# MoE entry: second early expert slot, reshuffled SBUF places for the expert loop, and a shortened tail from the output product to the router logits

A Trainium2 kernel in raw Bass, reviewed for correctness before it was run.

## The reference

~~~python
import jax, jax.numpy as jnp
from jax import lax
import numpy as np
D_MODEL = 1024
BATCH = 1
SEQ = 512
DEPTH = 2
CHUNK = 64
EPS = 1e-6
NEG = -1e30
A_HEADS = 8
A_KV_HEADS = 2
A_HEAD_DIM = 64
A_WINDOW = 128
A_WIN_CHUNKS = A_WINDOW // CHUNK
A_Q_W = A_HEADS * A_HEAD_DIM
A_KV_W = A_KV_HEADS * A_HEAD_DIM
B_HEADS = 8
B_Q_RANK = 384
B_KV_RANK = 256
B_NOPE_DIM = 64
B_ROPE_DIM = 32
B_V_DIM = 64
B_OUT_W = B_HEADS * B_V_DIM
ROPE_THETA = 10000.0
Q_BLOCK = 128
IN_W = A_Q_W + 2 * A_KV_W + B_Q_RANK + B_KV_RANK + B_ROPE_DIM
N_GROUPS = 8
EXPERTS_PER_GROUP = 8
N_EXPERTS = N_GROUPS * EXPERTS_PER_GROUP
TOP_K = 2
D_EXPERT = 256
MOE_BLOCK = 128
kernel_name = "hybrid_swa_mla_hmoe_trunk"
def rmsnorm(x, g):
    xf = x.astype(jnp.float32)
    y = xf * lax.rsqrt(jnp.mean(xf * xf, axis=-1, keepdims=True) + EPS)
    return (y * g.astype(jnp.float32)).astype(x.dtype)
def alibi_slopes(n_heads):
    return jnp.exp2(-8.0 * jnp.arange(1, n_heads + 1, dtype=jnp.float32) / n_heads)
def apply_rope(x, cos, sin):
    x1, x2 = jnp.split(x.astype(jnp.float32), 2, axis=-1)
    return jnp.concatenate([x1 * cos - x2 * sin, x1 * sin + x2 * cos], axis=-1).astype(x.dtype)
def swa_sink_attention(q, k, v, pos, sinks):
    B, S, H, hd = q.shape
    NC = S // CHUNK
    R = H // A_KV_HEADS
    KW = A_WIN_CHUNKS * CHUNK
    qc = q.reshape(B, NC, CHUNK, A_KV_HEADS, R, hd)
    def band(t):
        tc = t.reshape((B, NC, CHUNK) + t.shape[2:])
        parts = []
        for w in range(A_WIN_CHUNKS - 1, 0, -1):
            pad = [(0, 0), (w, 0)] + [(0, 0)] * (tc.ndim - 2)
            parts.append(jnp.pad(tc, pad)[:, :NC])
        parts.append(tc)
        return jnp.concatenate(parts, axis=2)
    kb, vb, pk = band(k), band(v), band(pos)
    s = jnp.einsum('bcqgrd,bckgd->bcgrqk', qc, kb).astype(jnp.float32) * (hd ** -0.5)
    src_chunk = jnp.arange(NC)[:, None] - (A_WIN_CHUNKS - 1) + jnp.arange(KW)[None, :] // CHUNK
    valid = src_chunk >= 0
    pq = pos.reshape(B, NC, CHUNK)
    dist = jnp.abs(pq[:, :, :, None] - pk[:, :, None, :]).astype(jnp.float32)
    slopes = alibi_slopes(H).reshape(A_KV_HEADS, R)
    s = s - slopes[None, None, :, :, None, None] * dist[:, :, None, None, :, :]
    s = jnp.where(valid[None, :, None, None, None, :], s, NEG)
    sink = sinks.astype(jnp.float32).reshape(A_KV_HEADS, R)[None, None, :, :, None, None]
    m = jnp.maximum(jnp.max(s, axis=-1, keepdims=True), sink)
    p = jnp.exp(s - m)
    p = p / (jnp.sum(p, axis=-1, keepdims=True) + jnp.exp(sink - m))
    o = jnp.einsum('bcgrqk,bckgd->bcqgrd', p.astype(v.dtype), vb)
    return o.reshape(B, S, H * hd)
def mla_attention(qn, qr, kn, kr, v):
    B, S, H, _ = qn.shape
    NB = S // Q_BLOCK
    scale = (B_NOPE_DIM + B_ROPE_DIM) ** -0.5
    key_chunk = jnp.arange(S) // CHUNK
    def block(args):
        i, qn_b, qr_b = args
        s = jnp.einsum('bqhd,bkhd->bhqk', qn_b, kn) + jnp.einsum('bqhd,bkd->bhqk', qr_b, kr)
        s = s.astype(jnp.float32) * scale
        q_chunk = (i * Q_BLOCK + jnp.arange(Q_BLOCK)) // CHUNK
        s = jnp.where(key_chunk[None, :] <= q_chunk[:, None], s, NEG)
        p = jax.nn.softmax(s, axis=-1)
        return jnp.einsum('bhqk,bkhd->bqhd', p.astype(v.dtype), v)
    qn_blocks = jnp.moveaxis(qn.reshape(B, NB, Q_BLOCK, H, B_NOPE_DIM), 1, 0)
    qr_blocks = jnp.moveaxis(qr.reshape(B, NB, Q_BLOCK, H, B_ROPE_DIM), 1, 0)
    o = lax.map(block, (jnp.arange(NB), qn_blocks, qr_blocks))
    return jnp.moveaxis(o, 0, 1).reshape(B, S, H * B_V_DIM)
def hierarchical_moe(x, w_group, b_group, w_er, b_er, w1, w3, w2):
    B, S, D = x.shape
    xt = x.reshape(-1, D)
    N = xt.shape[0]
    g_logits = (xt @ w_group + b_group).astype(jnp.float32)
    g_prob = jax.nn.softmax(g_logits, axis=-1)
    grp = jnp.argmax(g_logits, axis=-1)
    p_grp = jnp.take_along_axis(g_prob, grp[:, None], axis=-1)
    e_logits = (xt @ w_er + b_er).astype(jnp.float32).reshape(N, N_GROUPS, EXPERTS_PER_GROUP)
    e_logits = jnp.take_along_axis(e_logits, grp[:, None, None], axis=1)[:, 0]
    top_val, top_idx = lax.top_k(e_logits, TOP_K)
    comb = jax.nn.softmax(top_val, axis=-1) * p_grp
    expert_id = grp[:, None] * EXPERTS_PER_GROUP + top_idx
    A = N * TOP_K
    e_flat = expert_id.reshape(-1)
    tok = jnp.repeat(jnp.arange(N), TOP_K)
    wt = comb.reshape(-1)
    order = jnp.argsort(e_flat)
    e_s, tok_s, wt_s = e_flat[order], tok[order], wt[order]
    counts = jnp.zeros((N_EXPERTS,), jnp.int32).at[e_flat].add(1)
    start = jnp.cumsum(counts) - counts
    padded = (counts + MOE_BLOCK - 1) // MOE_BLOCK * MOE_BLOCK
    pend = jnp.cumsum(padded)
    pstart = pend - padded
    dest = pstart[e_s] + (jnp.arange(A) - start[e_s])
    n_blocks = -(-A // MOE_BLOCK) + N_EXPERTS
    cap = n_blocks * MOE_BLOCK
    xbuf = jnp.zeros((cap, D), x.dtype).at[dest].set(xt[tok_s])
    blk_expert = jnp.minimum(jnp.searchsorted(pend, jnp.arange(n_blocks) * MOE_BLOCK, side='right'), N_EXPERTS - 1)
    def run(args):
        e, xb = args
        h = jax.nn.silu(xb @ w1[e]) * (xb @ w3[e])
        return h @ w2[e]
    ybuf = lax.map(run, (blk_expert, xbuf.reshape(n_blocks, MOE_BLOCK, D))).reshape(cap, D)
    y = jax.ops.segment_sum(ybuf[dest] * wt_s[:, None].astype(x.dtype), tok_s, num_segments=N)
    return y.reshape(B, S, D)
def setup_inputs(seed: int = 0) -> dict:
    key = jax.random.key(seed)
    ks = jax.random.split(key, 32)
    f32 = jnp.float32
    def nrm(k, shape, fan_in):
        return jax.random.normal(k, shape, f32) * (fan_in ** -0.5)
    def gain(k, shape):
        return 1.0 + 0.01 * jax.random.normal(k, shape, f32)
    L, D = DEPTH, D_MODEL
    offset = jax.random.randint(ks[1], (BATCH, 1), 0, 4096, dtype=jnp.int32)
    positions = offset + jnp.arange(SEQ, dtype=jnp.int32)[None, :]
    return {
        "x": jax.random.normal(ks[0], (BATCH, SEQ, D), f32),
        "positions": positions,
        "norm_mix": gain(ks[2], (L, D)),
        "w_in": nrm(ks[3], (L, D, IN_W), D),
        "sinks": 0.5 * jax.random.normal(ks[4], (L, A_HEADS), f32),
        "q_norm": gain(ks[5], (L, B_Q_RANK)),
        "w_qb": nrm(ks[6], (L, B_Q_RANK, B_HEADS * (B_NOPE_DIM + B_ROPE_DIM)), B_Q_RANK),
        "kv_norm": gain(ks[7], (L, B_KV_RANK)),
        "w_kvb": nrm(ks[8], (L, B_KV_RANK, B_HEADS * (B_NOPE_DIM + B_V_DIM)), B_KV_RANK),
        "w_gate": nrm(ks[9], (L, D, 2 * D), D),
        "b_gate": 0.01 * jax.random.normal(ks[10], (L, 2 * D), f32),
        "w_oa": nrm(ks[11], (L, A_Q_W, D), A_Q_W),
        "w_ob": nrm(ks[12], (L, B_OUT_W, D), B_OUT_W),
        "w_out": nrm(ks[13], (L, D, D), D),
        "norm_ffn": gain(ks[14], (L, D)),
        "w_group": nrm(ks[15], (L, D, N_GROUPS), D),
        "b_group": 0.01 * jax.random.normal(ks[16], (L, N_GROUPS), f32),
        "w_er": nrm(ks[17], (L, D, N_EXPERTS), D),
        "b_er": 0.01 * jax.random.normal(ks[18], (L, N_EXPERTS), f32),
        "w1": nrm(ks[19], (L, N_EXPERTS, D, D_EXPERT), D),
        "w3": nrm(ks[20], (L, N_EXPERTS, D, D_EXPERT), D),
        "w2": nrm(ks[21], (L, N_EXPERTS, D_EXPERT, D), D_EXPERT),
        "norm_final": gain(ks[22], (D,)),
    }
def reference(x, positions, norm_mix, w_in, sinks, q_norm, w_qb, kv_norm, w_kvb, w_gate, b_gate,
              w_oa, w_ob, w_out, norm_ffn, w_group, b_group, w_er, b_er, w1, w3, w2, norm_final):
    B, S, D = x.shape
    splits = [int(v) for v in np.cumsum([A_Q_W, A_KV_W, A_KV_W, B_Q_RANK, B_KV_RANK])]
    half = B_ROPE_DIM // 2
    inv_freq = ROPE_THETA ** (-jnp.arange(half, dtype=jnp.float32) / half)
    ang = positions.astype(jnp.float32)[..., None] * inv_freq
    cos, sin = jnp.cos(ang), jnp.sin(ang)
    for l in range(DEPTH):
        h = rmsnorm(x, norm_mix[l])
        z = h @ w_in[l]
        aq, ak, av, bq, bkv, bkr = jnp.split(z, splits, axis=-1)
        oa = swa_sink_attention(aq.reshape(B, S, A_HEADS, A_HEAD_DIM),
                                ak.reshape(B, S, A_KV_HEADS, A_HEAD_DIM),
                                av.reshape(B, S, A_KV_HEADS, A_HEAD_DIM),
                                positions, sinks[l])
        qb = (rmsnorm(bq, q_norm[l]) @ w_qb[l]).reshape(B, S, B_HEADS, B_NOPE_DIM + B_ROPE_DIM)
        qn, qr = qb[..., :B_NOPE_DIM], qb[..., B_NOPE_DIM:]
        qr = apply_rope(qr, cos[:, :, None, :], sin[:, :, None, :])
        kvb = (rmsnorm(bkv, kv_norm[l]) @ w_kvb[l]).reshape(B, S, B_HEADS, B_NOPE_DIM + B_V_DIM)
        kn, vb = kvb[..., :B_NOPE_DIM], kvb[..., B_NOPE_DIM:]
        kr = apply_rope(bkr, cos, sin)
        ob = mla_attention(qn, qr, kn, kr, vb)
        gates = jax.nn.sigmoid(h @ w_gate[l] + b_gate[l])
        ga, gb = gates[..., :D], gates[..., D:]
        mix = ga * (oa @ w_oa[l]) + gb * (ob @ w_ob[l])
        x = x + mix @ w_out[l]
        h = rmsnorm(x, norm_ffn[l])
        x = x + hierarchical_moe(h, w_group[l], b_group[l], w_er[l], b_er[l], w1[l], w3[l], w2[l])
    return rmsnorm(x, norm_final)
_drawn_inputs = setup_inputs
def setup_inputs(seed=0):
    import zlib
    import numpy as np
    out = dict(_drawn_inputs(seed))
    spreads = {}
    factors = {'norm_mix': 3.96,
     'sinks': 25.92,
     'q_norm': 8.0,
     'kv_norm': 5.06,
     'b_gate': 8.0,
     'norm_final': 31.902,
     'b_group': 2.719,
     'b_er': 3.174}
    for name, (base, spread) in spreads.items():
        noise = np.random.default_rng([zlib.crc32(name.encode()), seed]).standard_normal(out[name].shape)
        drawn = base * np.exp(spread * noise) if base else spread * noise
        out[name] = __import__('jax').numpy.asarray(drawn.astype(out[name].dtype))
    for name, factor in factors.items():
        out[name] = (out[name] * factor).astype(out[name].dtype)
    return out
~~~

## The kernel before

This version passed the check below.

Parts that the change does not touch are left out, as marked.

~~~python
from contextlib import ExitStack
import numpy as np
import concourse.bass as bass
from concourse import mybir
F32 = mybir.dt.float32
F32R = mybir.dt.float32r
BF16 = mybir.dt.bfloat16
I32 = mybir.dt.int32
ALU = mybir.AluOpType
ACT = mybir.ActivationFunctionType
AX = mybir.AxisListType.X
P = 128
CHUNK = 64
A_KV, A_DIM = 2, 64
ROPE_THETA = 10000.0
EPS = 1e-6
BIG = 1e33
NEG = -1e30
UNIT = 2048
CAP, QUAD = 32, 4
KB = 1024
def hybrid_trunk(nc, x, positions, norm_mix, w_in, sinks, q_norm, w_qb, kv_norm, w_kvb, w_gate, b_gate,
                 w_oa, w_ob, w_out, norm_ffn, w_group, b_group, w_er, b_er, w1, w3, w2, norm_final, out):
    L, D, IN_W = w_in.shape
    T = x.shape[1]
    NT, KD = T // P, D // P
    AH = sinks.shape[1]
    AQ = AH * A_DIM
    QR, KVR = w_qb.shape[1], w_kvb.shape[1]
    HEADS = AH
    ROPE = IN_W - AQ - 2 * A_KV * A_DIM - QR - KVR
    HALF = ROPE // 2
    QD = w_qb.shape[2] // HEADS
    NOPE = QD - ROPE
    VD = w_kvb.shape[2] // HEADS - NOPE
    NG = w_group.shape[2]
    NE = w_er.shape[2] // NG
    FE = w1.shape[3]
    KQ, KKV = QR // P, KVR // P
    KC = KQ + KKV
    assert 4 < KC <= 8
    ZC = IN_W - AQ - A_KV * A_DIM
    ZQ, ZKV, ZKR = A_KV * A_DIM, A_KV * A_DIM + QR, A_KV * A_DIM + QR + KVR
    KO = AQ // P
    B_SCALE = float(QD) ** -0.5
    A_SCALE = float(A_DIM) ** -0.5
    slopes = [float(np.float32(2.0) ** np.float32(-8.0 * (h + 1) / AH)) for h in range(AH)]
    NR = NG + NG * NE
    NEX = NG * NE
    NQ, QU = NEX // QUAD, 3 * QUAD
    NENT = 2 * T // CAP
    NOQ = NENT // QUAD
    PAUSE = NQ // 2 - 1
    assert QUAD * CAP == P and NE % QUAD == 0
    xres = nc.dram_tensor("xres", (T, D), F32, kind="Internal").ap()
    masks = nc.dram_tensor("masks", (2, NT, T), F32, kind="Internal").ap()
    def tiles(ap):
        return ap.rearrange("(t p) d -> p t d", p=P)
    NCOL_T = IN_W - ZC
# ... lines 60 to 64 left out
    U_QKV = (U_Z2[1], len(plan))
    plan += [(w_gate, 0, KD, c, 2 * P) for c in range(0, 2 * D, 2 * P)]
    U_G = (U_QKV[1], len(plan))
    plan += [(w_oa, k, 2, 0, D) for k in range(0, KO, 2)]
    U_OA = (U_G[1], len(plan))
    plan += [(w_ob, k, 2, 0, D) for k in range(0, KO, 2)]
    U_OB = (U_OA[1], len(plan))
    plan += [(w_out, k, 2, 0, D) for k in range(0, KD, 2)]
    U_OUT = (U_OB[1], len(plan))
    ND = len(plan)
    RL_AT = [0, 1, 2, 9, 10, 11, 9, 10, 13, 12] + [9, 10, 11, 9, 10, 11, 9, 10] + [11, 9, 10, 11, 9, 10, 11, 9]
    HI_AT = [0, 1, 2, 4, 3, 4, 3, 6, 7, 4] + [3, 4, 3, 4, 3, 4, 3, 4] + [3, 4, 3, 4, 3, 4, 3, 4]
    LO_AT = [3, 0, 1] + RL_AT[3:]
    assert len(RL_AT) == len(HI_AT) == ND and U_Z1[1] == 3
    def user_before(at, n):
        return max((k for k in range(n) if at[k] == at[n]), default=None)
    ctx = ExitStack()
    with ctx:
        base = [-(-nc.sbuf_base // 64) * 64]
        def sb(name, shape, dt=F32, at=None):
            size = int(np.prod(shape[1:])) * (2 if dt == BF16 else 4)
            off = base[0] if at is None else place_of(at)
# ... lines 87 to 90 left out
            return nc.alloc_sbuf_tensor_at(name, shape, dt, offset=off)
        def place_of(at):
            at = int(at)
            for lo, hi, start in low_parts:
# ... lines 95 to 97 left out
        def sem(name):
            return ctx.enter_context(nc.semaphore(name))
# ... lines 100 to 175 left out
        sa = sb("sa", [P, 2, 2 * P + 8], F32, 153.25 * KB)
        on = sb("on", [P, 2, HEADS * VD], F32, 155.25 * KB + 64)
        negm, rsum, rden = (sb(n, [P, NT, 2, HEADS], F32, 159.25 * KB + 64 + 256 * i)
                            for i, n in enumerate(("negm", "rsum", "rden")))
        mh = sb("mh", [P, KD, T], F32R, 16 * KB)
        ml = sb("ml", [P, KD, T], F32R, 32 * KB)
        wr = sb("wr", [P, KD, NR], F32, 48 * KB)
        h6x = sb("h6x", [P, NT, D], F32, 84 * KB)
        h6t = sb("h6t", [P, KD, T], F32, 100.25 * KB)
        xt = sb("xt", [P, KD, P], F32, 100.25 * KB)
        turned = [sb(f"turned{i}", [P, NT, P], F32R, (104.25 + 2 * i) * KB) for i in range(2)]
        yh = sb("yh", [P, D], F32R, 108.25 * KB)
        yl = sb("yl", [P, D], F32R, 112.25 * KB)
        place_one = sb("place_one", [P, UNIT], F32, 108.25 * KB)
        scratch = sb("scratch", [P, D], F32, 108.25 * KB)
        osel = sb("osel", [P, NT, QUAD, CAP], F32, 40 * KB)
        lg = sb("lg", [P, NT, NR], F32, 40 * KB)
        slot_w4 = sb("slot_w4", [P, QUAD], F32, 42 * KB)
        slot_w = [sb(f"slot_w{i}", [P, 1], F32, 42 * KB + 32 * (i + 1)) for i in range(2)]
        rk = sb("rk", [P, NT, NEX], F32, 44 * KB)
        wt = sb("wt", [P, NT, NEX], F32, 45 * KB)
        sg = sb("sg", [P, FE], F32, 46 * KB)
        ht = sb("ht", [P, FE // P, P], F32, 47 * KB)
        hot_r = sb("hot_r", [P, NT, NEX], F32R, 47 * KB)
        r_at = [48 * KB]
        def small(name, shape):
            t = sb(name, shape, F32, r_at[0])
            r_at[0] += -(-int(np.prod(shape[1:])) * 4 // 32) * 32
            return t
        gmax = small("gmax", [P, NT])
        geq = small("geq", [P, NT, NG])
        ghot = small("ghot", [P, NT, NG])
# ... lines 208 to 229 left out
        ovf_f = small("ovf_f", [P, NENT + 1])
        assert r_at[0] <= 160.6 * KB
        rl_of = [place_of(k * KB) for k in (116.25, 124.25, 132.25, 140.25, 0, 8, 16, 24, 32)] + rl_at + [place_of(139 * KB), place_of(156.25 * KB)]
        hi_of = [place_of(k * KB) for k in (68, 76, 148.25)] + hi_st + [place_of(k * KB) for k in (40, 131, 147)]
        widths = [UNIT] * (len(rl_of) - 1) + [HEADS * QD]
        raws = [nc.alloc_sbuf_tensor_at(f"raw{i}", [P, c], F32, offset=o) for i, (o, c) in enumerate(zip(rl_of, widths))]
        lows = [nc.alloc_sbuf_tensor_at(f"wl{i}", [P, c], F32R, offset=o) for i, (o, c) in enumerate(zip(rl_of, widths))]
        highs = [nc.alloc_sbuf_tensor_at(f"wh{i}", [P, UNIT], F32R, offset=o) for i, o in enumerate(hi_of)]
        assert max([o + c * 4 for o, c in zip(rl_of, widths)] + [o + UNIT * 4 for o in hi_of]) <= limit
        ring_at = [place_of(k * KB) for k in (0, 8, 68, 76, 148.25, 116.25, 124.25, 132.25, 140.25)] + [
            rl_at[1], rl_at[2], hi_st[0], rl_at[0], hi_st[1]] + [place_of(k * KB) for k in (16, 24, 32)]
        ring_free = [U_G[1]] * 5 + [U_OB[1]] * 4 + [ND - 2, ND - 1, ND - 1] + [ND] * 5
        NRING = len(ring_at)
        NGROUP = 6
        assert NGROUP * QUAD >= NRING + 1 + QUAD
        ring = [nc.alloc_sbuf_tensor_at(f"we{i}", [P, UNIT], F32, offset=o) for i, o in enumerate(ring_at)]
        def last_unit_at(place):
            return max(u for u in range(1, NQ * QU) if (u - 1) % NRING == place)
        rows_more = nc.alloc_sbuf_tensor_at("rows_more", [P, KD, P], F32, offset=ring_at[QU])
        ps = [ctx.enter_context(nc.psum_tensor(f"ps{i}", [P, 512], F32)) for i in range(8)]
        d_names = """hk_done lk_done hi_done lo_done unit_used gmix_in small_in sq1_done v1_done diag_done h1_ps h1h_done
            h1l_done z1_ps z1_ev z2_ps z2_act z2_dve sqz_done v2_done rstd2_done c_ps ch_done cl_done ah_done al_done
            qkv_ps q_copied v_copied kn_copied q_roped k_ready qk_ps qt_ev kt_ev s_ps sink_put negm_done exp_done
            pt_ps pt_act pt_dve pv_done on_done ot_ps oth_done otl_done g_ps g_ev ga_sig gb_sig
            pa_ps pa_mul pb_ps pb_mul mix_done mh_done ml_done pool_in x6_in xo_ps xn_done gain2_in
            sq6_done v6_done rstd6_done h6_gain rows_done xt_ps
            xt_act xt_dve wr_done lg_ps ghot_ready gd_ready gexp_done td_ready texp_done hot_ready rank_ps count_ps weights_made emul_done
            dve_chain""".split()
        m_names = """used_m routed sel_made wc_ps wc_done xg_ps xa_done xb_done sig_done h_done ht_ps ht_done
            wt_ps wt_done half_ps yh_done yl_done cb_ps acc_done m_chain
            o_raw o_chain o_pe o_act o_dve""".split()
        S = {n: sem(n) for n in d_names}
# ... lines 262 to 276 left out
        def q_ready(eng, i):
            if i < NT - 1:
                eng.wait_ge(S["qkv_ps"], 2 * i + 1)
            else:
                eng.wait_ge(S["unit_used"], U_QKV[1] - 1)
        def kv_ready(eng, i):
            if i < NT - 1:
                eng.wait_ge(S["qkv_ps"], 2 * i + 2)
            else:
                eng.wait_ge(S["unit_used"], U_QKV[1])
        def dist_of(t):
            return dist[:, 0:P] if t == 0 else dist[:, (2 * t - 1) * P:(2 * t + 1) * P]
# ... lines 289 to 298 left out
        def landed(n):
            place = rl_place(n)
            return raw_d[place], 32 * (RL_AT[:n].count(place) + 1)
        def units_done(kind, n):
            return S[{"hi": "hi_done", "lo": "lo_done"}[kind]], n + 1 - U_Z1[1]
        def unit_of(q, part, i):
            return q * QU + part * QUAD + i
        def arrived(q, part):
            g = 3 * q + part
            return raw_m[g % NGROUP], 32 * QUAD * (g // NGROUP + 1)
        def unit_at(q, part, i):
            u = unit_of(q, part, i)
            return ring[(u - 1) % NRING] if u else place_one
        LAST_ORDER = [(0, 0), (1, 0), (0, 1), (1, 1), (2, 0), (2, 1), (3, 0), (3, 1)]
        def combined_at(q, t, h):
            return q * 2 * NT + (LAST_ORDER.index((t, h)) if q == NQ - 1 else 2 * t + h)
        def combine_bank(q, t, h):
            return ps[t + NT * h] if q == NQ - 1 else ps[6 + h]
        def rows_done_at(t):
            return max(combined_at(NQ - 1, t, h) for h in range(2)) + 1
        def turned_bank(q):
            return ps[3] if q else ps[6]
        def pieces(n, at, as_loaded=False):
            if n >= U_G[1]:
                return [(None, at[:, 0:cols_of(n)])]
            order = "p (g j d) -> p g j d" if as_loaded else "p (j g d) -> p g j d"
            w, k0, nk, _, cols = plan[n]
# ... lines 326 to 336 left out
        def first_unit(k):
            return next(n for n in range(*U_Z1) if plan[n][1] <= k < plan[n][1] + plan[n][2])
        def first_pieces(k, at, as_loaded=False):
            n = first_unit(k)
            return pieces(n, at, as_loaded)[2 * (k - plan[n][1]):2 * (k - plan[n][1]) + 2]
        def product_ready(eng, signal, m, groups, units):
            if m < groups - 1:
                eng.wait_ge(S[signal], m + 1)
            else:
                eng.wait_ge(S["unit_used"], units[1])
        PE_STEPS = {"xg0": 1, "xg1": 2, "wc": 3, "up": 4, "ht": 5, "wt": 6, "down": 7, "cb": 8}
        ACT_STEPS = {"xa": 1, "sig": 2, "ht": 3, "wt": 4, "yh": 5}
        DVE_STEPS = {"made": 1, "xb": 2, "wc": 3, "h": 4, "yl": 5, "acc": 7}
        PE_ALL, ACT_ALL, DVE_ALL = 7 + 2 * NT, 6, 6 + 2 * NT
# ... lines 351 to 369 left out
        def _(sp):
            for t in range(NT):
                sp.dma_start(xl[:, t, :], tiles(x[0])[:, t]).then_inc(x_in[t], 16)
            def load_dense(l, n):
                w, k0, nk, c0, cols = plan[n]
# ... lines 375 to 388 left out
            for l in range(L):
# ... lines 390 to 398 left out
                def dense(n):
                    before = user_before(RL_AT, n)
                    if before is not None:
                        sp.wait_ge(S["unit_used"], before + 1)
                    elif rl_place(n) == 12:
                        sp.wait_ge(S["unit_used"], U_Z1[1])
                    elif l:
                        sp.wait_ge(S["h1_ps"], 1)
                    load_dense(l, n)
                    if l and n == U_Z1[1] + 2:
                        for t in range(NT):
                            sp.wait_ge(S["acc_done"], rows_done_at(t))
                            sp.dma_start(tiles(xres)[:, t], xl[:, t, :]).then_inc(x_saved, 16)
                def load_expert(dst, got, part, ex):
                    if part < 2:
                        src = (w1, w3)[part][l].rearrange("e (p k) f -> e p (k f)", k=KD)
                    else:
                        src = w2[l].rearrange("e (p k) n -> e p (k n)", p=P)
                    sp.dma_start(dst, src[bass.ds(ex, 1)].rearrange("o p c -> (o p) c")).then_inc(got, 32)
                def expert_unit(u):
                    if u == 0:
                        sp.wait_ge(S["lg_ps"], NT)
                    elif u > NRING:
                        sp.wait_ge(S["used_m"], u - NRING + 1)
                    else:
                        sp.wait_ge(S["unit_used"], ring_free[u - 1])
                    q, part, i = u // QU, u % QU // QUAD, u % QUAD
                    got = raw_last[i] if (q, part) == (NQ - 1, 2) else arrived(q, part)[0]
                    load_expert(unit_at(q, part, i)[:, :], got, part, q * QUAD + i)
                first = list(range(U_Z1[1], U_Z1[1] + 3)) + [U_QKV[1] - 1, U_QKV[1] - 2]
                order = first + [n for n in range(U_Z1[1], ND) if n not in first]
                early = [n for n in order if (user_before(RL_AT, n) or 0) < U_G[1]]
                for n in early:
                    dense(n)
                if l:
                    sp.sem_clear(range(m_sems[0], m_sems[-1] + 1))
                sp.sem_inc(m_go, 1)
                ahead = 0
                for n in [n for n in order if n not in early]:
                    while ring_free[ahead] <= user_before(RL_AT, n):
                        ahead += 1
                        expert_unit(ahead)
                    dense(n)
                for u in [*range(ahead + 1, NRING + 1), 0, *range(NRING + 1, unit_of(PAUSE + 1, 0, 0))]:
                    expert_unit(u)
                def more(j):
                    sp.wait_ge(S["used_m"], unit_of(PAUSE + 1, 0, 0))
                    for part in range(3):
                        for i in range(QUAD):
                            ex = sp.value_load(ovf_i[0:1, bass.ds(j * QUAD + i, 1)], min_val=0, max_val=NEX - 1)
                            load_expert(ring[part * QUAD + i][:, :], S["o_raw"], part, ex)
                    by_pe(sp, j, "down")
                overflow(sp, more)
                for u in range(unit_of(PAUSE + 1, 0, 0), NQ * QU):
                    expert_unit(u)
                if l < L - 1:
                    sp.wait_ge(pool_over, l + 1)
# ... lines 456 to 464 left out
        def _(pool):
# ... lines 466 to 501 left out
            for l in range(L):
# ... lines 503 to 505 left out
                pool.wait_ge(S["h1_ps"], 2 * NT)
                pool.wait_ge(S["unit_used"], U_Z1[1])
                if l:
                    pool.wait_ge(x_saved, l * NT * 16)
# ... lines 510 to 514 left out
                if l:
                    pool.wait_ge(x_saved, l * NT * 16)
                pool.dma_start(xl[:, :, :], tiles(xres if l else x[0])).then_inc(S["x6_in"], 16)
                pool.dma_start(wr[:, :, 0:NG], w_group[l].rearrange("(k p) n -> p k n", p=P)).then_inc(S["pool_in"], 16)
                pool.dma_start(wr[:, :, NG:NR], w_er[l].rearrange("(k p) n -> p k n", p=P)).then_inc(S["pool_in"], 16)
# ... lines 520 to 527 left out
                for t in range(NT):
                    pool.wait_ge(S["xn_done"], 2 * t + 2)
                    nc.gpsimd.tensor_tensor(h6x[:, t, :].rearrange("p (k q) -> p q k", k=KD),
                                            xl[:, t, :].rearrange("p (q k) -> p q k", k=KD),
# ... lines 532 to 536 left out
        def _(act):
            def hi_room(n):
                act.wait_ge(*landed(n))
                before = user_before(HI_AT, n)
                if before is not None:
                    act.wait_ge(S["unit_used"], before + 1)
                if n == U_Z1[0]:
                    act.wait_ge(S["gmix_in"], 16)
# ... lines 545 to 564 left out
            for l in range(L):
# ... lines 566 to 704 left out
                def gate_out(m):
                    if m % 2:
                        act.wait_ge(S["unit_used"], U_G[0] + m // 2 + 1)
                    else:
                        act.wait_ge(S["g_ps"], m // 2 + 1)
# ... lines 710 to 713 left out
                NUN = NT * 2 * HEADS
# ... lines 715 to 760 left out
                for m in range(KD):
                    act.wait_ge(S["mix_done"], m + 1)
                    nc.scalar.activation(mh[:, m, :], ga[:, m, :], ACT.Copy).then_inc(S["mh_done"], 1)
                    if m == 3:
                        split_to(U_OUT[0] + 2)
                split_to(ND)
                act.wait_ge(m_go, l + 1)
                act.sem_inc(went_on, 1)
                nc.scalar.activation(rs2[:, 0, :], rs2[:, 1, :], ACT.Sqrt)
                for t in range(NT):
                    act.wait_ge(S["xn_done"], 2 * t + 2)
                    nc.scalar.activation(h6t[:, :, t * P:(t + 1) * P], xl[:, t, :].rearrange("p (k q) -> p k q", k=KD),
                                         ACT.Square, accum_out=ss[:, t:t + 1]).then_inc(S["sq6_done"], 1)
                    act.wait_ge(S["sq6_done"], t + 1)
                    act.wait_ge(S["xt_ps"], 2 * t + 1)
                    nc.scalar.activation(h6t[:, 0:KD // 2, t * P:(t + 1) * P],
                                         ps[2 * t][:, :].rearrange("p (k q) -> p k q", k=KD // 2), ACT.Copy
                                         ).then_inc(S["xt_act"], 1)
                act.wait_ge(S["v6_done"], 1)
                nc.scalar.activation(rstd[:, :], rs[:, :], ACT.Sqrt).then_inc(S["rstd6_done"], 1)
                act.wait_ge(S["rstd6_done"], 1)
                for t in range(NT):
                    act.wait_ge(S["h6_gain"], t + 1)
                    nc.scalar.activation(h6x[:, t, :], h6x[:, t, :], ACT.Copy, scale=rstd[:, t:t + 1]
                                         ).then_inc(S["rows_done"], 1)
                act.wait_ge(S["gd_ready"], 1)
                nc.scalar.activation(gexp[:, :, :], gdiff[:, :, :], ACT.Exp).then_inc(S["gexp_done"], 1)
                act.wait_ge(S["td_ready"], 1)
                nc.scalar.activation(wd[1][:, :], wd[0][:, :], ACT.Exp).then_inc(S["texp_done"], 1)
                nc.scalar.activation(rs2[:, 0, :], rs2[:, 1, :], ACT.Silu)
                def rows_first(q):
                    act.wait_ge(S["xg_ps"], 2 * q + 1)
                    nc.scalar.activation(xt[:, 0:KD // 2, :].rearrange("p k s -> p (k s)"), ps[0][:, :], ACT.Copy
                                         ).then_inc(S["xa_done"], 1)
                def weights_turned(q):
                    act.wait_ge(S["wt_ps"], q + 1)
                    nc.scalar.activation(turned[q % 2][:, :, :].rearrange("p t s -> p (t s)"), turned_bank(q)[:, :], ACT.Copy
                                         ).then_inc(S["wt_done"], 1)
                def act_quad(q):
                    act.wait_ge(S["used_m"], unit_of(q, 1, 0))
                    if q:
                        act.wait_ge(S["ht_ps"], q)
                    nc.scalar.activation(sg[:, :], ps[2][:, 0:FE], ACT.Silu).then_inc(S["sig_done"], 1)
                    if q == NQ - 1:
                        nc.scalar.activation(rs2[:, 0, :], rs2[:, 1, :], ACT.Sqrt)
                    if q < NQ - 1:
                        rows_first(q + 1)
                    act.wait_ge(S["ht_ps"], q + 1)
# ... lines 809 to 812 left out
                    for c in range(2):
                        if c == 0 and q == NQ - 1:
                            act.wait_ge(S["half_ps"], 1)
                        else:
                            act.wait_ge(S["used_m"], unit_of(q + 1, 0, 0))
                        nc.scalar.activation(yh[:, c * 512:(c + 1) * 512], ps[4 + c][:, :], ACT.Copy
                                             ).then_inc(S["yh_done"], 1)
                def act_more(j):
# ... lines 821 to 823 left out
                    by_pe(act, j, "up")
                    nc.scalar.activation(sg[:, :], ps[2][:, 0:FE], ACT.Silu).then_inc(S["o_act"], 1)
                    by_pe(act, j, "ht")
                    nc.scalar.activation(ht[:, :, :].rearrange("p j s -> p (j s)"), ps[2][:, 0:FE], ACT.Copy
# ... lines 828 to 857 left out
        def _(dve):
            V = nc.vector
# ... lines 860 to 864 left out
            def setup():
# ... lines 866 to 898 left out
                lim = float(np.nextafter(np.float32(np.pi), np.float32(0)))
                V.tensor_scalar(trig[4][:, :, :], r[:, :, :], lim, -lim, ALU.min, ALU.max).then_inc(trig_in, 1)
                seq0(V.tensor_scalar(trig[2][:, :, :], r[:, :, :], float(np.pi / 2), -two_pi, ALU.is_gt, ALU.mult))
                seq0(V.scalar_tensor_tensor(trig[3][:, :, :], r[:, :, :], float(np.pi / 2), trig[2][:, :, :],
                                            ALU.add, ALU.add))
                V.tensor_scalar(trig[5][:, :, :], trig[3][:, :, :], lim, -lim, ALU.min, ALU.max).then_inc(trig_in, 1)
                dve.wait_ge(trig_done, 2)
                dve.wait_ge(zero_st, 16)
# ... lines 907 to 932 left out
            def add_part(q, t, h):
                if q:
                    dve.wait_ge(S["acc_done"], combined_at(q - 1, t, h) + 1)
                else:
                    dve.wait_ge(S["xn_done"], 2 * NT)
                dve.wait_ge(S["cb_ps"], combined_at(q, t, h) + 1)
                cols = slice(h * 512, (h + 1) * 512)
# ... lines 940 to 943 left out
            for l in range(L):
# ... lines 945 to 1091 left out
                NUN = NT * 2 * HEADS
# ... lines 1093 to 1167 left out
                dve.wait_ge(m_go, l + 1)
                dve.sem_inc(went_on, 1)
                dve.wait_ge(S["x6_in"], 16)
                def add_out(i):
                    t, cols = i // 2, slice(i % 2 * 512, (i % 2 + 1) * 512)
                    product_ready(dve, "xo_ps", i, 2 * NT, U_OUT)
                    V.tensor_tensor(xl[:, t, cols], xl[:, t, cols], ps[i][:, :], ALU.add).then_inc(S["xn_done"], 1)
                def turned_out(t):
                    dve.wait_ge(S["xt_ps"], 2 * t + 2)
                    dve.wait_ge(S["sq6_done"], t + 1)
                    V.tensor_copy(h6t[:, KD // 2:KD, t * P:(t + 1) * P],
                                  ps[2 * t + 1][:, :].rearrange("p (k q) -> p k q", k=KD // 2)
                                  ).then_inc(S["xt_dve"], 1)
                add_out(0)
                for t in range(NT):
                    add_out(2 * t + 1)
                    if t < NT - 1:
                        add_out(2 * t + 2)
                    turned_out(t)
                dve.wait_ge(S["sq6_done"], NT)
                inverse_mean(vs[:, :], ss[:, :], rs[:, :], D, "").then_inc(S["v6_done"], 1)
                def bc(ap, n):
# ... lines 1190 to 1199 left out
                for t in range(NT):
                    dve.wait_ge(S["lg_ps"], t + 1)
                    last = V.scalar_tensor_tensor(lg[:, t, :], ps[2 * t][:, 0:NR], rstd[:, t:t + 1], br[:, :],
                                                  ALU.mult, ALU.add)
# ... lines 1204 to 1266 left out
                V.tensor_tensor(all_experts(wt[:, :, :]), in_groups, each_group(cws[:, :, :]), ALU.mult
                                ).then_inc(S["weights_made"], 1)
                dve.wait_ge(S["h6_gain"], NT)
                dve.wait_ge(S["count_ps"], 1)
# ... lines 1271 to 1328 left out
                def dve_quad(q):
                    dve.wait_ge(S["sig_done"], q + 1)
                    dve.wait_ge(S["used_m"], unit_of(q, 2, 0))
                    dve.wait_ge(S["wc_done"], q + 1)
                    V.scalar_tensor_tensor(sg[:, :], sg[:, :], slot_w[q % 2][:, 0:1], ps[3][:, 0:FE], ALU.mult, ALU.mult
# ... lines 1334 to 1441 left out
        def _(pe):
            MM = nc.tensor.matmul
            def mm3(dst, lh, ll, rh, rl, first, last):
                MM(dst, lh, rh, start=first, stop=False)
                MM(dst, lh, rl, start=False, stop=False)
                return MM(dst, ll, rh, start=False, stop=last)
            def stay_awake(n):
                for _ in range(n):
                    MM(ps[1][:, :], upper_r[:, :], upper_r[:, :].rearrange("p (o q) -> p o q", o=1)
# ... lines 1451 to 1453 left out
            for l in range(L):
                if l:
                    pe.wait_ge(d_go, l)
                    pe.sem_inc(went_on, 1)
                def part(n, k, c0, cols):
                    o = (k - plan[n][1]) * plan[n][4] + c0
                    return hi_at(n)[:, o:o + cols], lo_at(n)[:, o:o + cols]
                def columns_product(units, groups, act_h, act_l, signal, cols_of, free=None):
                    first_k, last_k = plan[units[0]][1], plan[units[1] - 1][1] + plan[units[1] - 1][2] - 1
                    for n in range(*units):
                        weights_in(n)
                        ks = range(plan[n][1], plan[n][1] + plan[n][2])
                        for m in range(groups):
# ... lines 1467 to 1471 left out
                            if n == units[1] - 1 and m < groups - 1:
                                last.then_inc(S[signal], 1)
                        last.then_inc(S["unit_used"], 1)
                if l == 0:
                    pe.wait_ge(ident_in, 1)
# ... lines 1477 to 1490 left out
                for k in range(KD):
# ... lines 1492 to 1506 left out
                    if k == plan[n][1] + plan[n][2] - 1:
                        last.then_inc(S["unit_used"], 1)
                def rows_product(units, act_h, act_l, cols, signal, free=None, after=None):
                    first_k, last_k = plan[units[0]][1], plan[units[1] - 1][1] + plan[units[1] - 1][2] - 1
                    for n in range(*units):
                        weights_in(n)
                        for i in range(2 * NT):
# ... lines 1514 to 1521 left out
                            if n == units[1] - 1 and i < 2 * NT - 1:
                                last.then_inc(S[signal], 1)
                                after(i)
                        last.then_inc(S["unit_used"], 1)
                def turn_latents(t):
                    pe.wait_ge(S["z2_act"], t + 1)
# ... lines 1528 to 1542 left out
                for i in range(NT + 1):
                    if i < NT:
# ... lines 1545 to 1557 left out
                        else:
                            last.then_inc(S["unit_used"], 2)
                        if i >= 2:
                            pe.wait_ge(S["kt_ev"], 2 * (i - 1))
                        for two in range(2):
                            for k in range(KKV):
                                wk = [w.rearrange("p (h two d) -> p two h d", two=2, d=NOPE)[:, two]
                                      for w in part(n0 + 2, k, 0, HEADS * 2 * NOPE)]
                                last = mm3(ps[o + 2 + two][:, :], ch[:, KQ + k, tok], cl[:, KQ + k, tok], *wk,
                                           k == 0, k == KKV - 1)
                        last.then_inc(S["qkv_ps" if i < NT - 1 else "unit_used"], 1)
                    if i >= 1:
                        t, o = i - 1, 4 * ((i - 1) % 2)
# ... lines 1571 to 1582 left out
                NUN = NT * 2 * HEADS
# ... lines 1584 to 1609 left out
                def gate_chunk(m, i):
# ... lines 1611 to 1624 left out
                    if i == 3:
                        last.then_inc(S["unit_used" if m % 2 else "g_ps"], 1)
                def out_turned(t, br_, bank):
                    pe.wait_ge(S["on_done"], 4 * t + 4)
# ... lines 1629 to 1688 left out
                def out_part(n, i):
                    t, half = i // 2, i % 2
                    tok = slice(t * P, (t + 1) * P)
                    if n == U_OUT[0]:
                        pe.wait_ge(S["pb_mul"], i + 1)
                    for k in range(plan[n][1], plan[n][1] + plan[n][2]):
                        last = mm3(ps[i][:, :], mh[:, k, tok], ml[:, k, tok], *part(n, k, half * 512, 512),
                                   k == 0, k == KD - 1)
                    return last
                def turn_tile(t):
                    pe.wait_ge(S["xn_done"], 2 * t + 2)
                    for k in range(KD):
                        last = nc.tensor.transpose(ps[2 * t + k // 4][:, k % 4 * P:(k % 4 + 1) * P],
                                                   xl[:, t, k * P:(k + 1) * P], ident[:, :])
                        if k % 4 == 3:
                            last.then_inc(S["xt_ps"], 1)
                def tile_logits(t):
                    pe.wait_ge(S["xt_act"], t + 1)
                    pe.wait_ge(S["xt_dve"], t + 1)
                    for k in range(KD):
                        last = MM(ps[2 * t][:, 0:NR], h6t[:, k, t * P:(t + 1) * P], wr[:, k, :],
                                  start=(k == 0), stop=(k == KD - 1))
                    last.then_inc(S["lg_ps"], 1)
                for n in range(*U_OUT):
                    weights_in(n)
                    pe.wait_ge(S["ml_done"], plan[n][1] + plan[n][2])
                    for i in range(2 * NT):
                        last = out_part(n, i)
                        if n == U_OUT[1] - 1:
                            last.then_inc(S["xo_ps" if i < 2 * NT - 1 else "unit_used"], 1)
                            if i >= 2 and i % 2 == 0:
                                turn_tile(i // 2 - 1)
                            if i >= 3 and i % 2 == 1:
                                if i == 3:
                                    pe.wait_ge(S["wr_done"], 1)
                                tile_logits(i // 2 - 1)
                    if n < U_OUT[1] - 1:
                        last.then_inc(S["unit_used"], 1)
                turn_tile(NT - 1)
                stay_awake(3)
                tile_logits(NT - 1)
                stay_awake(24)
                pe.wait_ge(S["hot_ready"], 1)
                ranks_at = ps[7][:, 0:NT * NEX]
                hot = hot_r[:, :, :].rearrange("p t e -> p (t e)")
                MM(ranks_at, upper_r[:, :], hot, start=True, stop=False)
                for s_ in range(1, NT):
                    last = MM(ranks_at[:, s_ * NEX:], ones_r[:, :], hot[:, 0:(NT - s_) * NEX], start=False,
                              stop=(s_ == NT - 1))
# ... lines 1738 to 1808 left out
                def selection_turned(q):
                    turn_selection(turned_bank(q), "wt_ps")
                def weigh(q):
                    if q == 0:
                        pe.wait_ge(S["weights_made"], 1)
                    if q >= 2:
                        pe.wait_ge(S["yl_done"], 2 * (q - 2) + 1)
                    weigh_slots(lambda t: wt[:, t, q * QUAD:(q + 1) * QUAD], "wc_ps")
                def down(q):
# ... lines 1818 to 1824 left out
                    pe.wait_ge(S["ht_done"], q + 1)
                    pe.wait_ge(S["wc_done"], min(q + 2, NQ))
                    if q:
                        pe.wait_ge(S["yl_done"], 2 * q)
# ... lines 1829 to 1842 left out
                def pe_more(j):
                    pe.wait_ge(S["wt_done"], PAUSE + 2)
                    pe.wait_ge(S["xa_done"], PAUSE + 2)
                    pe.wait_ge(S["xb_done"], PAUSE + 2)
                    by_dve(pe, j, "made")
                    gather_half(0, "o_pe")
                    gather_half(1, "o_pe")
                    at = QUAD * NEX + P
                    weigh_slots(lambda t: scratch[:, at + t * QUAD:at + (t + 1) * QUAD], "o_pe")
                    pe.wait_ge(S["o_raw"], j * (QU * 32) + QU * 32)
                    by_act(pe, j, "xa")
                    by_dve(pe, j, "xb")
                    up_half(0, rows_more, lambda i: ring[i][:, :])
                    up_half(1, rows_more, lambda i: ring[QUAD + i][:, :]).then_inc(S["o_pe"], 1)
                    by_dve(pe, j, "h")
                    turn_hidden("o_pe")
                    turn_selection(ps[3], "o_pe")
                    by_act(pe, j, "ht")
                    down_all(lambda i: ring[2 * QUAD + i][:, :]).then_inc(S["o_pe"], 1)
                    by_act(pe, j, "wt")
                    by_dve(pe, j, "yl", 1)
                    for i in range(2 * NT):
                        if i >= 2:
                            by_dve(pe, j, "acc", i - 2)
                        combine_part(ps[6 + i % 2], turned[1][:, i // 2, :], slice(i % 2 * 512, (i % 2 + 1) * 512)
                                     ).then_inc(S["o_pe"], 1)
                gather(0)
                weigh(0)
                for q in range(NQ):
                    up(q, 0)
                    if q == 0:
                        selection_turned(0)
                    elif q - 1 != PAUSE:
                        combine(q - 1)
                    up(q, 1)
                    if q < NQ - 1:
                        gather(q + 1)
                        weigh(q + 1)
                    hidden(q)
                    if q < NQ - 1:
                        selection_turned(q + 1)
                    down(q)
                    if q == PAUSE:
                        combine(q)
                        pe.wait_ge(S["acc_done"], (q + 1) * 2 * NT)
                        overflow(pe, pe_more)
                combine(NQ - 1)
_INS = ["x", "positions", "norm_mix", "w_in", "sinks", "q_norm", "w_qb", "kv_norm", "w_kvb", "w_gate", "b_gate",
        "w_oa", "w_ob", "w_out", "norm_ffn", "w_group", "b_group", "w_er", "b_er", "w1", "w3", "w2", "norm_final"]
def kernel(**inputs):
# ... lines 1893 to 1896 left out
    for name in _INS:
        a = np.ascontiguousarray(inputs[name])
        arrays[f"in_{name}"] = a
        args.append(nc.dram_tensor(f"in_{name}", a.shape, mybir.dt.from_np(a.dtype), kind="ExternalInput").ap())
    args.append(nc.dram_tensor("out_0", inputs["x"].shape, F32, kind="ExternalOutput").ap())
# ... lines 1902 to 1905 left out
~~~

## The change

The change starts the expert phase sooner. A second weight unit gets a place of its own (`place_two`, over the finished `h6t`), so the 17-place ring begins at unit 2; `xt`, `turned`, `sg` and `ht` move to make room. The last token tile reaches the router faster: its transposes are split in two halves, the logits begin on the first half, and its sum of squares leaves the critical path by writing its unwanted elementwise result over tile 0's finished columns. `weigh(0)` moves behind the first up-projection.

~~~diff
--- before.py
+++ after.py
@@ -181,22 +181,22 @@
         ml = sb("ml", [P, KD, T], F32R, 32 * KB)
         wr = sb("wr", [P, KD, NR], F32, 48 * KB)
         h6x = sb("h6x", [P, NT, D], F32, 84 * KB)
         h6t = sb("h6t", [P, KD, T], F32, 100.25 * KB)
-        xt = sb("xt", [P, KD, P], F32, 100.25 * KB)
-        turned = [sb(f"turned{i}", [P, NT, P], F32R, (104.25 + 2 * i) * KB) for i in range(2)]
+        xt = sb("xt", [P, KD, P], F32, 48 * KB)
+        turned = [sb(f"turned{i}", [P, NT, P], F32R, (100.25 + 2 * i) * KB) for i in range(2)]
         yh = sb("yh", [P, D], F32R, 108.25 * KB)
         yl = sb("yl", [P, D], F32R, 112.25 * KB)
-        place_one = sb("place_one", [P, UNIT], F32, 108.25 * KB)
+        place_one, place_two = (sb(n, [P, UNIT], F32, at * KB) for n, at in (("place_one", 108.25), ("place_two", 100.25)))
         scratch = sb("scratch", [P, D], F32, 108.25 * KB)
         osel = sb("osel", [P, NT, QUAD, CAP], F32, 40 * KB)
         lg = sb("lg", [P, NT, NR], F32, 40 * KB)
         slot_w4 = sb("slot_w4", [P, QUAD], F32, 42 * KB)
         slot_w = [sb(f"slot_w{i}", [P, 1], F32, 42 * KB + 32 * (i + 1)) for i in range(2)]
         rk = sb("rk", [P, NT, NEX], F32, 44 * KB)
         wt = sb("wt", [P, NT, NEX], F32, 45 * KB)
-        sg = sb("sg", [P, FE], F32, 46 * KB)
-        ht = sb("ht", [P, FE // P, P], F32, 47 * KB)
+        sg = sb("sg", [P, FE], F32, 104.25 * KB)
+        ht = sb("ht", [P, FE // P, P], F32, 105.25 * KB)
         hot_r = sb("hot_r", [P, NT, NEX], F32R, 47 * KB)
         r_at = [48 * KB]
         def small(name, shape):
             t = sb(name, shape, F32, r_at[0])
@@ -240,12 +240,12 @@
             rl_at[1], rl_at[2], hi_st[0], rl_at[0], hi_st[1]] + [place_of(k * KB) for k in (16, 24, 32)]
         ring_free = [U_G[1]] * 5 + [U_OB[1]] * 4 + [ND - 2, ND - 1, ND - 1] + [ND] * 5
         NRING = len(ring_at)
         NGROUP = 6
-        assert NGROUP * QUAD >= NRING + 1 + QUAD
+        assert NGROUP * QUAD >= NRING + 2 + QUAD - 1
         ring = [nc.alloc_sbuf_tensor_at(f"we{i}", [P, UNIT], F32, offset=o) for i, o in enumerate(ring_at)]
         def last_unit_at(place):
-            return max(u for u in range(1, NQ * QU) if (u - 1) % NRING == place)
+            return max(u for u in range(2, NQ * QU) if (u - 2) % NRING == place)
         rows_more = nc.alloc_sbuf_tensor_at("rows_more", [P, KD, P], F32, offset=ring_at[QU])
         ps = [ctx.enter_context(nc.psum_tensor(f"ps{i}", [P, 512], F32)) for i in range(8)]
         d_names = """hk_done lk_done hi_done lo_done unit_used gmix_in small_in sq1_done v1_done diag_done h1_ps h1h_done
             h1l_done z1_ps z1_ev z2_ps z2_act z2_dve sqz_done v2_done rstd2_done c_ps ch_done cl_done ah_done al_done
@@ -307,9 +307,9 @@
             g = 3 * q + part
             return raw_m[g % NGROUP], 32 * QUAD * (g // NGROUP + 1)
         def unit_at(q, part, i):
             u = unit_of(q, part, i)
-            return ring[(u - 1) % NRING] if u else place_one
+            return ring[(u - 2) % NRING] if u >= 2 else (place_one, place_two)[u]
         LAST_ORDER = [(0, 0), (1, 0), (0, 1), (1, 1), (2, 0), (2, 1), (3, 0), (3, 1)]
         def combined_at(q, t, h):
             return q * 2 * NT + (LAST_ORDER.index((t, h)) if q == NQ - 1 else 2 * t + h)
         def combine_bank(q, t, h):
@@ -415,14 +415,14 @@
                     else:
                         src = w2[l].rearrange("e (p k) n -> e p (k n)", p=P)
                     sp.dma_start(dst, src[bass.ds(ex, 1)].rearrange("o p c -> (o p) c")).then_inc(got, 32)
                 def expert_unit(u):
-                    if u == 0:
+                    if u < 2:
                         sp.wait_ge(S["lg_ps"], NT)
-                    elif u > NRING:
+                    elif u >= NRING + 2:
                         sp.wait_ge(S["used_m"], u - NRING + 1)
                     else:
-                        sp.wait_ge(S["unit_used"], ring_free[u - 1])
+                        sp.wait_ge(S["unit_used"], ring_free[u - 2])
                     q, part, i = u // QU, u % QU // QUAD, u % QUAD
                     got = raw_last[i] if (q, part) == (NQ - 1, 2) else arrived(q, part)[0]
                     load_expert(unit_at(q, part, i)[:, :], got, part, q * QUAD + i)
                 first = list(range(U_Z1[1], U_Z1[1] + 3)) + [U_QKV[1] - 1, U_QKV[1] - 2]
@@ -435,12 +435,12 @@
                 sp.sem_inc(m_go, 1)
                 ahead = 0
                 for n in [n for n in order if n not in early]:
                     while ring_free[ahead] <= user_before(RL_AT, n):
+                        expert_unit(ahead + 2)
                         ahead += 1
-                        expert_unit(ahead)
                     dense(n)
-                for u in [*range(ahead + 1, NRING + 1), 0, *range(NRING + 1, unit_of(PAUSE + 1, 0, 0))]:
+                for u in [*range(ahead + 2, NRING + 2), 0, 1, *range(NRING + 2, unit_of(PAUSE + 1, 0, 0))]:
                     expert_unit(u)
                 def more(j):
                     sp.wait_ge(S["used_m"], unit_of(PAUSE + 1, 0, 0))
                     for part in range(3):
@@ -766,17 +766,24 @@
                 split_to(ND)
                 act.wait_ge(m_go, l + 1)
                 act.sem_inc(went_on, 1)
                 nc.scalar.activation(rs2[:, 0, :], rs2[:, 1, :], ACT.Sqrt)
-                for t in range(NT):
+                def squared(t, at):
                     act.wait_ge(S["xn_done"], 2 * t + 2)
-                    nc.scalar.activation(h6t[:, :, t * P:(t + 1) * P], xl[:, t, :].rearrange("p (k q) -> p k q", k=KD),
+                    nc.scalar.activation(h6t[:, :, at * P:(at + 1) * P], xl[:, t, :].rearrange("p (k q) -> p k q", k=KD),
                                          ACT.Square, accum_out=ss[:, t:t + 1]).then_inc(S["sq6_done"], 1)
-                    act.wait_ge(S["sq6_done"], t + 1)
+                def turned_first(t):
                     act.wait_ge(S["xt_ps"], 2 * t + 1)
                     nc.scalar.activation(h6t[:, 0:KD // 2, t * P:(t + 1) * P],
                                          ps[2 * t][:, :].rearrange("p (k q) -> p k q", k=KD // 2), ACT.Copy
                                          ).then_inc(S["xt_act"], 1)
+                for t in range(NT - 1):
+                    squared(t, t)
+                    act.wait_ge(S["sq6_done"], t + 1)
+                    turned_first(t)
+                turned_first(NT - 1)
+                act.wait_ge(S["lg_ps"], 1)
+                squared(NT - 1, 0)
                 act.wait_ge(S["v6_done"], 1)
                 nc.scalar.activation(rstd[:, :], rs[:, :], ACT.Sqrt).then_inc(S["rstd6_done"], 1)
                 act.wait_ge(S["rstd6_done"], 1)
                 for t in range(NT):
@@ -789,8 +796,10 @@
                 nc.scalar.activation(wd[1][:, :], wd[0][:, :], ACT.Exp).then_inc(S["texp_done"], 1)
                 nc.scalar.activation(rs2[:, 0, :], rs2[:, 1, :], ACT.Silu)
                 def rows_first(q):
                     act.wait_ge(S["xg_ps"], 2 * q + 1)
+                    if q == 0:
+                        act.wait_ge(S["weights_made"], 1)
                     nc.scalar.activation(xt[:, 0:KD // 2, :].rearrange("p k s -> p (k s)"), ps[0][:, :], ACT.Copy
                                          ).then_inc(S["xa_done"], 1)
                 def weights_turned(q):
                     act.wait_ge(S["wt_ps"], q + 1)
@@ -1173,9 +1182,10 @@
                     product_ready(dve, "xo_ps", i, 2 * NT, U_OUT)
                     V.tensor_tensor(xl[:, t, cols], xl[:, t, cols], ps[i][:, :], ALU.add).then_inc(S["xn_done"], 1)
                 def turned_out(t):
                     dve.wait_ge(S["xt_ps"], 2 * t + 2)
-                    dve.wait_ge(S["sq6_done"], t + 1)
+                    if t < NT - 1:
+                        dve.wait_ge(S["sq6_done"], t + 1)
                     V.tensor_copy(h6t[:, KD // 2:KD, t * P:(t + 1) * P],
                                   ps[2 * t + 1][:, :].rearrange("p (k q) -> p k q", k=KD // 2)
                                   ).then_inc(S["xt_dve"], 1)
                 add_out(0)
@@ -1694,19 +1704,20 @@
                     for k in range(plan[n][1], plan[n][1] + plan[n][2]):
                         last = mm3(ps[i][:, :], mh[:, k, tok], ml[:, k, tok], *part(n, k, half * 512, 512),
                                    k == 0, k == KD - 1)
                     return last
-                def turn_tile(t):
-                    pe.wait_ge(S["xn_done"], 2 * t + 2)
-                    for k in range(KD):
+                def turn_tile(t, part=range(KD)):
+                    pe.wait_ge(S["xn_done"], 2 * t + (2 if part[-1] >= KD // 2 else 1))
+                    for k in part:
                         last = nc.tensor.transpose(ps[2 * t + k // 4][:, k % 4 * P:(k % 4 + 1) * P],
                                                    xl[:, t, k * P:(k + 1) * P], ident[:, :])
                         if k % 4 == 3:
                             last.then_inc(S["xt_ps"], 1)
                 def tile_logits(t):
                     pe.wait_ge(S["xt_act"], t + 1)
-                    pe.wait_ge(S["xt_dve"], t + 1)
                     for k in range(KD):
+                        if k == KD // 2:
+                            pe.wait_ge(S["xt_dve"], t + 1)
                         last = MM(ps[2 * t][:, 0:NR], h6t[:, k, t * P:(t + 1) * P], wr[:, k, :],
                                   start=(k == 0), stop=(k == KD - 1))
                     last.then_inc(S["lg_ps"], 1)
                 for n in range(*U_OUT):
@@ -1720,13 +1731,14 @@
                                 turn_tile(i // 2 - 1)
                             if i >= 3 and i % 2 == 1:
                                 if i == 3:
                                     pe.wait_ge(S["wr_done"], 1)
+                                if i == 2 * NT - 1:
+                                    turn_tile(NT - 1, range(KD // 2))
                                 tile_logits(i // 2 - 1)
                     if n < U_OUT[1] - 1:
                         last.then_inc(S["unit_used"], 1)
-                turn_tile(NT - 1)
-                stay_awake(3)
+                turn_tile(NT - 1, range(KD // 2, KD))
                 tile_logits(NT - 1)
                 stay_awake(24)
                 pe.wait_ge(S["hot_ready"], 1)
                 ranks_at = ps[7][:, 0:NT * NEX]
@@ -1866,12 +1878,12 @@
                             by_dve(pe, j, "acc", i - 2)
                         combine_part(ps[6 + i % 2], turned[1][:, i // 2, :], slice(i % 2 * 512, (i % 2 + 1) * 512)
                                      ).then_inc(S["o_pe"], 1)
                 gather(0)
-                weigh(0)
                 for q in range(NQ):
                     up(q, 0)
                     if q == 0:
+                        weigh(0)
                         selection_turned(0)
                     elif q - 1 != PAUSE:
                         combine(q - 1)
                     up(q, 1)
~~~

## The check

The check is the build for the chip, then a run in the instruction-level simulator with its race detector on. The run must end, and the outputs must be finite and agree with the reference within bounds. The ways it can end:

A. it passes
B. a data race: two accesses to the same memory (SBUF, PSUM or DRAM) that nothing orders, a PSUM bank conflict among them
C. a semaphore race: a wait that different increments can meet, or an increment or clear that is not ordered with a wait and can change what the wait sees
D. deadlock or hang: instructions wait on each other for ever, whether the build finds the cycle, the simulator stops, or the run times out
E. NaN or inf turns up in an output or on the way
F. wrong values: finite, but they differ from the reference by more than the check allows
G. a read of memory that was never written or still holds another tile's data, or an access out of bounds
H. the build refuses the kernel: no space, an operand or instruction that the hardware rules do not allow, or a check of the builder such as low-precision accumulation
I. the chip stops the program with an error

## The review, before the run

**Ring arithmetic.** NT=4, KD=8, QU=12 and NRING=17. Units 2..18 use `ring_free[u - 2]`, indices 0..16. For u ≥ 19 the previous holder of `ring[(u - 2) % NRING]` is u−17, and `used_m >= u - NRING + 1` covers it. `expert_unit(ahead + 2)` before `ahead += 1` checks the same `ring_free` entry that the `while` tested. The final list issues every remaining unit below 96 once. Group semaphores: the first unit of group g+6 is 4g+24 and needs `used_m >= 4g+8`, so group g has been consumed. The new assert is 24 ≥ 22. The overflow pass still starts at `used_m` 96 and finishes before unit 96. Safe.

**Split transposes.** `turn_tile(NT - 1, range(KD // 2))` waits for `xn_done` 7, which covers `add_out(6)`: columns 0..511 of tile 3 and the read of `ps[6]`. The second half waits for 8. `xt_ps` reaches 7 and then 8, matching the waits of `turned_first(3)` and `turned_out(3)`. DVE reaches `add_out(6)` before `turned_out(2)`, so there is no cycle. Safe.

**Logits.** The first four matmuls need only `xt_act`, and `xt_dve` is awaited at k=4. They write `ps[2t]`, which ACT has read, while DVE reads `ps[2t+1]`. Safe.

**New places in the expert loop.** `place_two` spans 100.25–108.25 KB, over `turned`, `sg` and `ht`. `sg` is first written after `used_m >= 4`, so unit 1 has been read. `turned[0]` follows `wt_ps` from transposes issued after `up(0, 0)`, and `ht` comes later still. `xt` at 48 KB lies over `wr` and the first small routing tensors. The added `weights_made` wait guards ACT's first write, and DVE's half follows in its own program behind a `dve_chain` wait. Small tensors read after `weights_made` are not shown, which leaves some risk.

**`weigh(0)` after `up(0, 0)`.** This hangs only if DVE waits for `wc_ps` before producing its half of `xt`. The order in `DVE_STEPS` is xb then wc, so a hang is unlikely.

**`h6t` against the early units: least trust.** `h6t` spans 100.25–116.25 KB, 2 KB per k, so `place_two` lies over k=0..3 and `place_one` over k=4..7. Both DMAs wait only for `sp.wait_ge(S["lg_ps"], NT)`.

Before the change, each tile's Square preceded its `xt_act` on ACT, with a `sq6_done` wait between. `lg_ps` = 4 therefore implied that every write to `h6t` had ended.

ACT now runs `turned_first(NT - 1)`, then `act.wait_ge(S["lg_ps"], 1)`, then `squared(NT - 1, 0)`. That call writes `h6t[:, :, 0:P]`, the first 512 bytes of each 2 KB row in all eight k.

The fourth `lg_ps` comes from `tile_logits(3)`. It needs `xt_act` 4, signalled before this Square on ACT, and `xt_dve` 4, whose `sq6_done` wait was removed for t=3. DVE's `sq6_done >= NT` comes after `turned_out(3)` and does not feed `lg_ps`. SP's other waits before units 0 and 1 are on `unit_used`, which does not depend on this Square either.

The Square on ACT and the DMA writes of units 0 and 1 thus touch the same bytes with no semaphore path between them. The Trainium skill's architecture page says engines run in parallel and synchronise only through semaphores.

On the clock the Square likely ends first. It can start near the second-half transposes and lasts about 1.1 µs; `lg_ps` 4 still needs those transposes, DVE's copy and four matmuls, and the DMA has its own latency. Values would then be right, but a detector that follows semaphore order reports the overlap in the first layer. Waiting for `sq6_done >= NT` in the `u < 2` branch would close it.

The Square against tile 0's own readers is safe: `lg_ps` 1 covers PE's reads and both earlier writers of those columns.

**Numerics.** The arithmetic is unchanged; `ss[:, 3]` is still complete before `inverse_mean`.

Chances: A 0.13, B 0.75, C 0.02, D 0.04, E 0.01, F 0.03, G 0.01, H 0.01, I 0.00.

Forecast: B

## The result

The version failed with a data race.

~~~text
RaceCondition: Single-core race (core 0)
WRITE(place_one_141) without proper synchronization with prior op WRITE(h6t_135) which is Activation instruction #325, but this WRITE is only synchronized with Activation instructions through #324. The current op is SDMA packets on HWDGE queue of SP (qSPDynamicHW) engines 0,1,2,3,4,5,6,7,8,9,10,11,12,13,14,15 (#56 on engine 0).
Prior Instruction I-2383 : ACT Activation wait:S[xn_done]>=8 out=[dt.float32@h6t_135_set:[[4096, 128], [512, 8], [1, 128]], dt.float32@ss_68_set+3:[[4, 128], [1, 1]]] in=[dt.float32@xl_92_set+3072:[[4096, 128], [1, 1024]], 0, 1, 0] func=ActivationFunctionType.Square  update:S[sq6_done]++1
Current Instruction I-352 :  SP DMACopy wait:S[lg_ps]>=4 out=[dt.float32@place_one_141_set:[[2048, 128], [1, 2048]]] in=[dt.float32@in_w1_set:[[2048, 128], [1, 2048]]] queue=qSPDynamicHW mode=Copy oob_is_err=True cce_op=AluOpType.bypass single_packet=False ant_dge_precooked=True  update:S[raw_m0]+=32
~~~

## The repair

A later version passed the same check. Against the failing version:

~~~diff
--- before.py
+++ after.py
@@ -412,18 +412,19 @@
                 def load_expert(dst, got, part, ex):
                     if part < 2:
                         src = (w1, w3)[part][l].rearrange("e (p k) f -> e p (k f)", k=KD)
                     else:
                         src = w2[l].rearrange("e (p k) n -> e p (k n)", p=P)
                     sp.dma_start(dst, src[bass.ds(ex, 1)].rearrange("o p c -> (o p) c")).then_inc(got, 32)
                 def expert_unit(u):
                     if u < 2:
                         sp.wait_ge(S["lg_ps"], NT)
+                        sp.wait_ge(S["sq6_done"], NT)
                     elif u >= NRING + 2:
                         sp.wait_ge(S["used_m"], u - NRING + 1)
                     else:
                         sp.wait_ge(S["unit_used"], ring_free[u - 2])
                     q, part, i = u // QU, u % QU // QUAD, u % QUAD
                     got = raw_last[i] if (q, part) == (NQ - 1, 2) else arrived(q, part)[0]
                     load_expert(unit_at(q, part, i)[:, :], got, part, q * QUAD + i)
                 first = list(range(U_Z1[1], U_Z1[1] + 3)) + [U_QKV[1] - 1, U_QKV[1] - 2]
                 order = first + [n for n in range(U_Z1[1], ND) if n not in first]
~~~

## Why

**What collides.** `h6t` starts at 100.25 KB and holds eight rows of `T` fp32 values, 2 KB each, so it ends at 116.25 KB. `place_one` starts at 108.25 KB and is 8 KB long, so it lies over rows k=4..7. The new `place_two` at 100.25 KB lies over rows k=0..3.

The change moved the last tile's Square. `squared(NT - 1, 0)` still reads tile 3 of `xl`, but its elementwise result goes to `h6t[:, :, 0:P]`. That is the first 512 bytes of each of the eight rows, so it touches both places.

The tool shows these two accesses:
- The prior instruction waits for `xn_done` 8, which is 2·3+2, and reads `xl` from element 3072, which is 3·1024. It writes `h6t` with no offset, as 8 rows of 128. This is `squared(NT - 1, 0)`.
- The current instruction reads `in_w1` from offset 0, writes `place_one` and increments `raw_m0`. This is unit 0 of the first layer.

**Why nothing orders them.** Unit 0 is issued after `sp.wait_ge(S["lg_ps"], NT)`. The fourth `lg_ps` comes from `tile_logits(3)`, which waits for `xt_act` 4 and `xt_dve` 4.

On ACT, `turned_first(NT - 1)` gives `xt_act` 4, and it stands before the Square in program order. On DVE, `turned_out(3)` gives `xt_dve` 4, and `if t < NT - 1:` removed its wait on `sq6_done` for that tile. The chain behind `lg_ps` 4 therefore stops just before the Square. The message says the same: the write is synchronised with Activation "through #324", and the Square is #325.

DVE's `sq6_done >= NT` comes after `turned_out(3)` and leads to `v6_done`, not to `lg_ps`.

**Why the earlier version passed.** There each tile's Square was followed on ACT by `act.wait_ge(S["sq6_done"], t + 1)`, and only then by the copy that signals `xt_act`. DVE also waited for `sq6_done`. Four `lg_ps` increments implied four finished Squares, so the single wait in `expert_unit` was enough. The change kept that wait while taking away part of what it stood for.

**The repair.** Its only added line is `sp.wait_ge(S["sq6_done"], NT)`, in the `u < 2` branch. In the printed code only the Squares increment `sq6_done`, one engine issues them, and the one for tile 3 comes last. A count of 4 is therefore that Square's own completion.

This is a cure and not a silencing: it puts a real edge between the write on ACT and the DMA. It serves unit 0 and unit 1 alike. The `lg_ps` wait must stay, because it covers PE's reads of `h6t`.

The added wait closes no cycle in the printed code. The Square needs `xn_done` 8, `xt_ps` 7 (through the copy before it) and `lg_ps` 1, and none of these needs unit 0 or 1. The version with this line passed.

**What stays open.** The tool stopped at unit 0. By the code, unit 1's write to `place_two` was unordered in the same way, but no message shows it. The message calls the Square the prior instruction, but no run shows which of the two writes would come first on a chip.

## On a chip

It could do harm: the Trainium skill's "Trainium Architecture — The Big Picture" says the engines run in parallel and synchronise only through semaphores, and none joins these two writes. If the Square lands after the DMA, squares replace part of the weights in units 0 and 1, and the results for tokens sent to those experts can be wrong with no error; if it lands first, as the order of the work makes likely, the values are right. This rests on that page and the code; not run on a chip.

## The review in hindsight

The review was right in letter and cause. The deciding step was to ask what `lg_ps` = 4 proved before and after the change: "Before the change, each tile's Square preceded its `xt_act` on ACT". It then found that the fourth count needs `turned_first(NT - 1)` and `turned_out(3)`, neither of which now follows the Square. It computed the overlap in bytes for both places, kept likely timing apart from ordering, and named the same wait that the repair adds.

One sentence is too narrow. "SP's other waits before units 0 and 1 are on `unit_used`" leaves out the second layer, where the printed SP code also waits on `h1_ps` and `acc_done`. Neither can order this Square, and the reported race is in the first layer, so the conclusion stands.

## What to carry to other kernels

When a write is moved later on its engine, list every wait elsewhere that relied on it being finished, including waits on another semaphore that covered it only through a chain. Recount what each such value now proves. An elementwise result nobody reads is still a write: its destination needs ordering edges from the earlier users and to the next user of those bytes, under every name that lies over them. Where the chain is broken, look for a wait on the moved instruction's own completion count, check that no other increment can supply that count, and check what the old wait must still cover.
